# Gated neighbourhood attention layer with RMS norms and residual, in float32

A Trainium2 kernel in Tile, and a series of changes to it. Each change is traced through the code, then its result is given.

`na_block` runs one loop over 512 weight tiles: 448 for the input projection (8 head pairs, 7 block products of 8 tiles each) and 64 for the output projection. `prep` runs two tiles ahead and splits each weight tile into a `hi` and a `lo` float32r part, so that TensorE forms each product from three matmuls into PSUM. `combine` turns the seven block products of a step into the four output blocks and scales them by the row factors in `rc`. The attention of each head pair is spread over later iterations through the `beside` lists, whose entries run after the matmuls of their iteration. The tile framework derives all semaphores from the order in which the code emits accesses, and each tag's slots go to its tiles in the order of their first writes.

## The reference

~~~python
import jax
import jax.numpy as jnp
from jax import lax
import numpy as np
D_MODEL = 2048
BATCH = 1
SEQ = 512
DEPTH = 1
GRID_W = 64
N_MIXERS = 2
N_NA_LAYERS = (DEPTH + N_MIXERS - 1) // N_MIXERS
N_MLA_LAYERS = DEPTH // N_MIXERS
RMS_EPS = 1e-6
NA_HEADS = 16
NA_HEAD_DIM = 128
NA_WIDTH = NA_HEADS * NA_HEAD_DIM
NA_KH_MAX = 8
NA_KW = 16
MLA_HEADS = 16
Q_LORA_RANK = 512
KV_LORA_RANK = 512
QK_NOPE_DIM = 128
QK_ROPE_DIM = 64
QK_HEAD_DIM = QK_NOPE_DIM + QK_ROPE_DIM
V_HEAD_DIM = 128
MLA_WIDTH = MLA_HEADS * V_HEAD_DIM
MLA_IN_DIM = Q_LORA_RANK + KV_LORA_RANK + QK_ROPE_DIM + MLA_WIDTH
ROPE_THETA = 10000.0
Q_BLOCK = 128
kernel_name = "hybrid_na_mla_sandwich_encoder"
def rms_norm(x, g):
    xf = x.astype(jnp.float32)
    y = xf * lax.rsqrt(jnp.mean(xf * xf, axis=-1, keepdims=True) + RMS_EPS)
    return (y * g.astype(jnp.float32)).astype(x.dtype)
def rope_tables(length):
    inv_freq = 1.0 / (ROPE_THETA ** (jnp.arange(0, QK_ROPE_DIM, 2, dtype=jnp.float32) / QK_ROPE_DIM))
    ang = jnp.arange(length, dtype=jnp.float32)[:, None] * inv_freq[None, :]
    return jnp.cos(ang), jnp.sin(ang)
def apply_rope(x, cos, sin):
    xf = x.astype(jnp.float32)
    x1, x2 = xf[..., 0::2], xf[..., 1::2]
    c, s = cos[None, :, None, :], sin[None, :, None, :]
    out = jnp.stack([x1 * c - x2 * s, x1 * s + x2 * c], axis=-1)
    return out.reshape(x.shape).astype(x.dtype)
def neighbourhood_attention(q, k, v, rpb):
    B, L, H, Dh = q.shape
    rows = L // GRID_W
    kh = min(NA_KH_MAX, rows)
    kw = NA_KW
    qg = q.reshape(B, rows, GRID_W, H, Dh)
    kg = k.reshape(B, rows, GRID_W, H, Dh)
    vg = v.reshape(B, rows, GRID_W, H, Dh)
    col = jnp.arange(GRID_W)
    col_start = jnp.clip(col - kw // 2, 0, GRID_W - kw)
    col_idx = col_start[:, None] + jnp.arange(kw)[None, :]
    dc = col_idx - col[:, None] + (kw - 1)
    scale = Dh ** -0.5
    def one_row(r):
        row_start = jnp.clip(r - kh // 2, 0, rows - kh)
        k_rows = lax.dynamic_slice_in_dim(kg, row_start, kh, axis=1)
        v_rows = lax.dynamic_slice_in_dim(vg, row_start, kh, axis=1)
        k_nb = jnp.take(k_rows, col_idx, axis=2)
        v_nb = jnp.take(v_rows, col_idx, axis=2)
        q_r = lax.dynamic_index_in_dim(qg, r, axis=1, keepdims=False)
        s = jnp.einsum('bqhd,bxqyhd->bhqxy', q_r, k_nb).astype(jnp.float32) * scale
        dr = row_start + jnp.arange(kh) - r + (NA_KH_MAX - 1)
        bias = rpb[:, dr[None, :, None], dc[:, None, :]]
        s = s + bias[None].astype(jnp.float32)
        p = jax.nn.softmax(s.reshape(B, H, GRID_W, kh * kw), axis=-1)
        p = p.reshape(B, H, GRID_W, kh, kw).astype(v.dtype)
        return jnp.einsum('bhqxy,bxqyhd->bqhd', p, v_nb)
    out = lax.map(one_row, jnp.arange(rows))
    return jnp.transpose(out, (1, 0, 2, 3, 4)).reshape(B, L, H * Dh)
def dense_attention(q, k, v, scale):
    B, L, H, Dq = q.shape
    Dv = v.shape[-1]
    nb = L // Q_BLOCK
    qb = jnp.transpose(q.reshape(B, nb, Q_BLOCK, H, Dq), (1, 0, 2, 3, 4))
    def one_block(qi):
        s = jnp.einsum('bqhd,bkhd->bhqk', qi, k).astype(jnp.float32) * scale
        p = jax.nn.softmax(s, axis=-1).astype(v.dtype)
        return jnp.einsum('bhqk,bkhd->bqhd', p, v)
    o = lax.map(one_block, qb)
    return jnp.transpose(o, (1, 0, 2, 3, 4)).reshape(B, L, H * Dv)
def na_mixer(h, w_in, rpb):
    B, L, _ = h.shape
    q, k, v, z = jnp.split(h @ w_in, 4, axis=-1)
    shp = (B, L, NA_HEADS, NA_HEAD_DIM)
    o = neighbourhood_attention(q.reshape(shp), k.reshape(shp), v.reshape(shp), rpb)
    return o, z
def mla_mixer(h, w_in, q_norm, w_q_b, kv_norm, w_kv_b):
    B, L, _ = h.shape
    splits = [Q_LORA_RANK, Q_LORA_RANK + KV_LORA_RANK, Q_LORA_RANK + KV_LORA_RANK + QK_ROPE_DIM]
    c_q, c_kv, k_rope, z = jnp.split(h @ w_in, splits, axis=-1)
    q = (rms_norm(c_q, q_norm) @ w_q_b).reshape(B, L, MLA_HEADS, QK_HEAD_DIM)
    kv = (rms_norm(c_kv, kv_norm) @ w_kv_b).reshape(B, L, MLA_HEADS, QK_NOPE_DIM + V_HEAD_DIM)
    cos, sin = rope_tables(L)
    q = jnp.concatenate([q[..., :QK_NOPE_DIM], apply_rope(q[..., QK_NOPE_DIM:], cos, sin)], axis=-1)
    k_r = apply_rope(k_rope[:, :, None, :], cos, sin)
    k = jnp.concatenate([kv[..., :QK_NOPE_DIM],
                         jnp.broadcast_to(k_r, (B, L, MLA_HEADS, QK_ROPE_DIM))], axis=-1)
    v = kv[..., QK_NOPE_DIM:]
    o = dense_attention(q, k, v, QK_HEAD_DIM ** -0.5)
    return o, z
def setup_inputs(seed: int = 0) -> dict:
    key = jax.random.key(seed)
    ks = jax.random.split(key, 13)
    def w(k, shape, fan_in):
        return jax.random.normal(k, shape, jnp.float32) * fan_in ** -0.5
    def gain(k, shape):
        return 1.0 + 0.05 * jax.random.normal(k, shape, jnp.float32)
    return {
        "x": jax.random.normal(ks[0], (BATCH, SEQ, D_MODEL), jnp.float32),
        "norm_pre": gain(ks[1], (DEPTH, D_MODEL)),
        "norm_post": gain(ks[2], (DEPTH, D_MODEL)),
        "na_w_in": w(ks[3], (N_NA_LAYERS, D_MODEL, 4 * NA_WIDTH), D_MODEL),
        "na_rpb": 0.1 * jax.random.normal(ks[4], (N_NA_LAYERS, NA_HEADS, 2 * NA_KH_MAX - 1, 2 * NA_KW - 1), jnp.float32),
        "na_w_out": w(ks[5], (N_NA_LAYERS, NA_WIDTH, D_MODEL), NA_WIDTH),
        "mla_w_in": w(ks[6], (N_MLA_LAYERS, D_MODEL, MLA_IN_DIM), D_MODEL),
        "mla_q_norm": gain(ks[7], (N_MLA_LAYERS, Q_LORA_RANK)),
        "mla_w_q_b": w(ks[8], (N_MLA_LAYERS, Q_LORA_RANK, MLA_HEADS * QK_HEAD_DIM), Q_LORA_RANK),
        "mla_kv_norm": gain(ks[9], (N_MLA_LAYERS, KV_LORA_RANK)),
        "mla_w_kv_b": w(ks[10], (N_MLA_LAYERS, KV_LORA_RANK, MLA_HEADS * (QK_NOPE_DIM + V_HEAD_DIM)), KV_LORA_RANK),
        "mla_w_out": w(ks[11], (N_MLA_LAYERS, MLA_WIDTH, D_MODEL), MLA_WIDTH),
    }
def reference(x, norm_pre, norm_post, na_w_in, na_rpb, na_w_out, mla_w_in, mla_q_norm,
              mla_w_q_b, mla_kv_norm, mla_w_kv_b, mla_w_out):
    for i in range(DEPTH):
        h = rms_norm(x, norm_pre[i])
        j = i // N_MIXERS
        if i % N_MIXERS == 0:
            o, z = na_mixer(h, na_w_in[j], na_rpb[j])
            w_out = na_w_out[j]
        else:
            o, z = mla_mixer(h, mla_w_in[j], mla_q_norm[j], mla_w_q_b[j], mla_kv_norm[j], mla_w_kv_b[j])
            w_out = mla_w_out[j]
        y = (o * jax.nn.silu(z)) @ w_out
        x = x + rms_norm(y, norm_post[i])
    return x
_drawn_inputs = setup_inputs
def setup_inputs(seed=0):
    import zlib
    import numpy as np
    out = dict(_drawn_inputs(seed))
    spreads = {}
    factors = {}
    for name, (base, spread) in spreads.items():
        noise = np.random.default_rng([zlib.crc32(name.encode()), seed]).standard_normal(out[name].shape)
        drawn = base * np.exp(spread * noise) if base else spread * noise
        out[name] = jnp.asarray(drawn.astype(out[name].dtype))
    for name, factor in factors.items():
        out[name] = (out[name] * factor).astype(out[name].dtype)
    return out
~~~

## The kernel

This version passes the check below.

~~~python
from contextlib import ExitStack
import numpy as np
import concourse.bass as bass
import concourse.tile as tile
from concourse import mybir
from concourse._compat import with_exitstack
from concourse.masks import make_identity
F32 = mybir.dt.float32
F32R = mybir.dt.float32r
AF = mybir.ActivationFunctionType
ALU = mybir.AluOpType
P = 128
D = 2048
L = 512
GRID_W = 64
ROWS = L // GRID_W
HEADS = 16
HD = 128
KW = 16
KT = D // P
EPS = 1e-6
SCALE = HD ** -0.5
NEG = -1.0e30
TBL = 48
WARM = 8
SHIFT = P // 2
NSTEP = HEADS // 2
NPASS = 7
KH = KT // 2
SLOTS = NPASS * KH
A11, S1, A12, N2, A22, N4, N3 = range(NPASS)
B11, B12, B21, B22 = range(4)
NRAW = 4
AHEAD = 2
@with_exitstack
def na_block(ctx: ExitStack, tc: tile.TileContext, xT, x, gpre, gpost, w_in, w_out, rpb, mask, out):
    nc = tc.nc
    PSUM = bass.MemoryType.PSUM
    cp = ctx.enter_context(tc.tile_pool(name="cp", bufs=1))
    wp = ctx.enter_context(tc.tile_pool(name="wp", bufs=3))
    ag = ctx.enter_context(tc.tile_pool(name="ag", bufs=1))
    ap = ctx.enter_context(tc.tile_pool(name="ap", bufs=4))
    sp = ctx.enter_context(tc.tile_pool(name="sp", bufs=1))
    pm = ctx.enter_context(tc.tile_pool(name="pm", bufs=1, space=PSUM))
    px = ctx.enter_context(tc.tile_pool(name="px", bufs=2, space=PSUM))
    dp = ctx.enter_context(tc.tile_pool(name="dp", bufs=1, space=bass.MemoryType.DRAM))
    def small(tag, name, dt=F32):
        return ap.tile([P, L], dt, tag=tag, name=name)
    def pair(name):
        return ap.tile([P, 2, L], F32, tag="c", name=name, bufs=6)
    halves = {}
    def pair_half(i):
        if i % 2 == 0:
            halves[i] = pair(f"yg{i}")
        return halves[i - i % 2][:, i % 2, :]
    gcol = cp.tile([P, KT], F32, name="gcol")
    nc.scalar.dma_start(gcol, gpre)
    nc.scalar.preload_act_table_set("exp_and_others")
    ident = cp.tile([P, P], F32, name="ident")
    make_identity(nc, ident)
    warm = px.tile([P, P], F32, tag="T", name="warm")
    for i in range(WARM):
        nc.tensor.matmul(warm, ident, ident, start=True, stop=True)
    mhalf = cp.tile([P, 4], F32, name="mhalf")
    nc.gpsimd.memset(mhalf, -0.5)
    mask_sb = cp.tile([P, 3, 32], F32, name="mask_sb")
    edge = {}
    for i, zero in ((0, slice(0, 64)), (3, slice(192, 256))):
        edge[i] = cp.tile([P, 256], F32, name=f"edge{i}")
        nc.gpsimd.memset(edge[i][:, zero], 0.0)
    rc = cp.tile([P, 4], F32, name="rc")
    part = cp.tile([P, 4, 4], F32, name="part")
    ms = cp.tile([P, 4], F32, name="ms")
    A = {(k, o): ag.tile([P, 2, 256], F32R, tag=f"a{k}_{o}", name=f"a{k}_{o}") for k in range(KH) for o in range(NPASS)}
    T = [cp.tile([P, L], F32, name=f"t{k}") for k in range(KH)]
    def load_t(step, q, k):
        nc.sync.dma_start(T[k], w_in[step, q, k])
    X = {}
    def load_x(k, half):
        kk, late = k % KH, k >= KH
        if k not in X:
            if late:
                X[k] = small("v" if kk < 4 else "z", f"x{k}")
            elif kk < 4:
                X[k] = small("qk", f"x{k}")
            else:
                if kk % 2 == 0:
                    X["c", kk] = pair(f"x{k}")
                X[k] = X["c", kk - kk % 2][:, kk % 2, :]
        hs = slice(256 * half, 256 * half + 256)
        nc.sync.dma_start(X[k][:, hs], xT[k][:, hs])
    def scale_x(k, half):
        t = X[k][:, 256 * half : 256 * half + 256]
        nc.scalar.activation(t, t, AF.Copy, scale=gcol[:, k : k + 1])
        return t
    def split_a(src, k, o):
        hi, lo = A[k, o][:, 0, :], A[k, o][:, 1, :]
        nc.scalar.copy(hi, src)
        nc.vector.tensor_tensor(lo, src, hi.bitcast(F32), ALU.subtract)
    def prep_a(o, k):
        x0, x1 = (X.get(k), X.get(k + KH))
        h0, h1 = slice(0, 256), slice(256, 512)
        if o == A11:
            split_a(scale_x(k, 0), k, o)
        elif o == S1:
            a, b = scale_x(k, 1), scale_x(k + KH, 1)
            s = sp.tile([P, 256], F32, tag=f"p{1 + k % 2}", name=f"s1_{k}")
            nc.vector.tensor_tensor(s, a, b, ALU.subtract)
            split_a(s, k, o)
        elif o == A12:
            split_a(scale_x(k + KH, 0), k, o)
            nc.vector.tensor_tensor(x0[:, h1], x0[:, h0], x0[:, h1], ALU.subtract)
        elif o == N2:
            nc.vector.tensor_tensor(x0[:, h0], x1[:, h1], x0[:, h1], ALU.add)
            split_a(x0[:, h0], k, o)
        elif o == A22:
            split_a(x1[:, h1], k, o)
        elif o == N4:
            nc.vector.tensor_tensor(x0[:, h0], x1[:, h0], x0[:, h0], ALU.subtract)
            split_a(x0[:, h0], k, o)
        else:
            split_a(x0[:, h1], k, o)
    x_v = x.rearrange("(r c) d -> c r d", c=GRID_W)
    out_v = out.rearrange("(r c) d -> c r d", c=GRID_W)
    def square_x(i):
        j, n = divmod(i, 4)
        ns = slice(n * L, (n + 1) * L)
        t = sp.tile([P, L], F32, tag=("bm", "braw")[i % 2], name=f"sq{i}")
        if j == 0:
            nc.sync.dma_start(t[0:64, :], x_v[56:64, :, ns])
            nc.sync.dma_start(t[64:128, :], x_v[0:8, :, ns])
        else:
            nc.sync.dma_start(t, x_v[16 * j - 8 : 16 * j + 8, :, ns])
        return lambda: nc.scalar.activation(t, t, AF.Square, accum_out=part[:, j, n : n + 1])
    def rstd():
        nc.vector.reduce_sum(ms, part, axis=mybir.AxisListType.X)
        nc.vector.tensor_scalar(ms, ms, 1.0 / D, EPS, ALU.mult, ALU.add)
        nc.gpsimd.tensor_tensor(rc, ms, mhalf, ALU.pow)
    NIN = NSTEP * SLOTS
    NOUT = 4 * KT
    N = NIN + NOUT
    def where(m):
        return m // SLOTS, m % SLOTS // KH, m % KH
    def is_raw(m):
        return m >= NIN or where(m)[1] != 0
    raws, at_prep = {}, {}
    seq = [m for m in range(N) if is_raw(m)]
    for i, m in enumerate(seq):
        e = max(m - 6, seq[i - NRAW] if i >= NRAW else 0)
        at_prep.setdefault(e, []).append(m)
    def load_raw(m):
        raws[m] = wp.tile([P, L], F32, tag="raw", name=f"raw{m}", bufs=NRAW)
        if m < NIN:
            step, p, k = where(m)
            src = w_in[step, (None, B12, B21, B22, B21, B22, B22)[p], k]
        else:
            n, k = divmod(m - NIN, KT)
            src = w_out[n, k]
        nc.sync.dma_start(raws[m], src)
    W = {}
    def prep(m):
        if m < NIN:
            step, p, k = where(m)
            if step == 0:
                prep_a(p, k)
        src = raws.pop(m) if is_raw(m) else T[k]
        if m < NIN and p in (1, 3, 4, 6):
            nc.vector.tensor_tensor(T[k], T[k], src, ALU.add)
            src = T[k]
        hi = wp.tile([P, L], F32R, tag="hi", name=f"hi{m}")
        lo = wp.tile([P, L], F32R, tag="lo", name=f"lo{m}")
        nc.scalar.copy(hi, src)
        nc.vector.tensor_tensor(lo, src, hi.bitcast(F32), ALU.subtract)
        W[m] = (hi, lo)
        if m < NIN:
            if p == 4:
                load_t(step, B12, k)
            elif p == 6 and step + 1 < NSTEP:
                load_t(step + 1, B11, k)
        for r in at_prep.get(m, ()):
            load_raw(r)
    U, C = {}, {}
    def chain(p):
        return "XYXYZYZ"[p]
    def mm_in(m):
        step, p, k = where(m)
        c = chain(p)
        if p in (0, 1, 4) and k == 0:
            b = (step + (c == "Y")) % 2
            U[c] = [pm.tile([P, L], F32, tag=f"u{2 * b + s}", name=f"u{step}{c}{s}") for s in range(2)]
        hi, lo = W.pop(m)
        a = A[k, p]
        ops = [(a[:, i, s * P : (s + 1) * P], w, s) for i, w in ((0, hi), (1, hi), (0, lo)) for s in range(2)]
        if k == KH - 1:
            ops.sort(key=lambda op: op[2])
        seen = set()
        for n, (l, r, s) in enumerate(ops):
            nc.tensor.matmul(
                U[c][s],
                l,
                r,
                start=p in (0, 1, 4) and k == 0 and s not in seen,
                stop=k == KH - 1 and n in (2, 5),
                skip_group_check=True,
            )
            seen.add(s)
        if k == KH - 1:
            combine(step, p)
    def combine(step, p):
        u = U[chain(p)]
        c = C.setdefault(step, {})
        if p == 0:
            c["12"] = pair(f"s1_{step}")
            for s in range(2):
                nc.scalar.copy(c["12"][:, s, :], u[s])
        elif p == 1:
            c["21"] = pair(f"s5_{step}")
            for s in range(2):
                nc.scalar.copy(c["21"][:, s, :], u[s])
        elif p == 2:
            c["11"] = pair(f"c11_{step}")
            for s in range(2):
                if step:
                    nc.scalar.activation(c["11"][:, s, :], u[s], AF.Copy, scale=rc[:, s : s + 1])
                else:
                    nc.scalar.copy(c["11"][:, s, :], u[s])
        elif p == 3:
            c["22"] = pair(f"e_{step}")
            for s in range(2):
                nc.vector.tensor_tensor(c["22"][:, s, :], u[s], c["12"][:, s, :], ALU.subtract)
            nc.vector.tensor_tensor(c["21"], c["22"], c["21"], ALU.subtract)
        elif p == 4:
            for s in range(2):
                nc.vector.tensor_tensor(c["22"][:, s, :], u[s], c["22"][:, s, :], ALU.add)
        elif p == 5:
            for s in range(2):
                nc.vector.tensor_tensor(c["12"][:, s, :], u[s], c["12"][:, s, :], ALU.subtract)
            for s in range(2):
                if step == 0:
                    scale_c(c["11"], s, 0)
                scale_c(c["12"], s, 0)
        else:
            for s in range(2):
                nc.vector.tensor_tensor(c["21"][:, s, :], u[s], c["21"][:, s, :], ALU.subtract)
                nc.vector.tensor_tensor(c["22"][:, s, :], c["22"][:, s, :], u[s], ALU.subtract)
            for s in range(2):
                scale_c(c["21"], s, 2)
            for s in range(2):
                scale_c(c["22"], s, 2)
    def scale_c(t, s, j):
        nc.scalar.activation(t[:, s, :], t[:, s, :], AF.Copy, scale=rc[:, j + s : j + s + 1])
    T_of, q_of, k_of, z_of, v_of, bm_of, s_of, p_of, pt_of, col_of, g_of = ({} for _ in range(11))
    graw = dp.tile([HEADS, P, L], F32, name="graw")
    def split_v(pr, half):
        src = C[pr][("12", "22")[half]][:, :, 0:256]
        hi = ap.tile([P, 2, 256], F32R, tag="v", name=f"vh{pr}_{half}")
        lo = ap.tile([P, 2, 256], F32R, tag="v", name=f"vl{pr}_{half}")
        nc.scalar.copy(hi, src)
        nc.vector.tensor_tensor(lo, src, hi.bitcast(F32), ALU.subtract)
        v_of[pr, half] = (hi, lo)
    def turn(h, kind):
        pr, b = divmod(h, 2)
        cols, at = (("12", "22"), 256 + b * P) if kind == "z" else (("11", "21"), 2 * b * P + (kind == "k") * P)
        t = px.tile([P, L], F32, tag="T", name=f"t{kind}{h}")
        for j in range(4):
            src = C[pr][cols[j // 2]][:, j % 2, at : at + P]
            if j:
                dst = t[:, j * P - SHIFT : (j + 1) * P - SHIFT]
            else:
                dst = bass.AP(t.tensor, t.offset + L - SHIFT, [t.ap[0], [SHIFT - L, 2], [1, SHIFT]])
            nc.tensor.transpose(dst, src, ident)
        T_of[h, kind] = t
    def split_q(h):
        t = T_of.pop((h, "q"))
        hi, lo = small("qk", f"q{h}h", F32R), small("qk", f"q{h}l", F32R)
        nc.scalar.activation(hi, t, AF.Copy, scale=SCALE)
        nc.vector.scalar_tensor_tensor(lo, t, SCALE, hi.bitcast(F32), ALU.mult, ALU.subtract)
        q_of[h] = (hi, lo)
    def split(t, name):
        hi, lo = small("qk", f"{name}h", F32R), small("qk", f"{name}l", F32R)
        nc.scalar.copy(hi, t)
        nc.vector.tensor_tensor(lo, t, hi.bitcast(F32), ALU.subtract)
        return hi, lo
    def split_k(h):
        k_of[h] = split(T_of.pop((h, "k")), f"k{h}")
    def gate0(h):
        t = T_of[h, "z"]
        a, m = small("z", f"za{h}"), small("z", f"zm{h}")
        nc.scalar.activation(a, t, AF.Abs)
        nc.scalar.activation(m, t, AF.Relu, scale=-1.0)
        z_of[h] = (a, m)
    def gate1(h):
        a, m = z_of[h]
        nc.scalar.activation(a, a, AF.Tanh, scale=0.5)
        nc.scalar.activation(m, m, AF.Exp, scale=-1.0)
    def gate2(h):
        a, m = z_of[h]
        nc.vector.scalar_tensor_tensor(a, a, 1.0, m, ALU.add, ALU.mult)
        nc.vector.tensor_tensor(m, T_of.pop((h, "z")), a, ALU.mult)
        z_of[h] = m
    def load_bias(h):
        raw = sp.tile([P, L], F32, tag="braw", name=f"braw{h}")
        src = bass.AP(rpb.tensor, rpb.offset + h * 15 * TBL, [[1, 16], [TBL, 8], [1, 7 * TBL + 32]])
        nc.sync.dma_start(raw[:, 0 : 7 * TBL + 32], src)
        bm_of[h] = (raw, sp.tile([P, 3, 256], F32, tag="bm", name=f"bm{h}"))
    def bias(h, i):
        raw, bm = bm_of[h]
        rev = bass.AP(raw.tensor, raw.offset + 7 * TBL + 31, [raw.ap[0], [-1, 32], [-TBL, 8]])
        nc.vector.tensor_tensor(
            bm[:, i, :].rearrange("p (a b) -> p a b", b=8),
            rev,
            mask_sb[:, i, :].unsqueeze(2).to_broadcast([P, 32, 8]),
            ALU.add,
        )
    WIN = {0: (0, 64), 1: (64, 256), 2: (192, 0), 3: (256, 192)}
    VALID = {0: (64, 256), 1: (0, 256), 2: (0, 256), 3: (0, 192)}
    def scores(h, a):
        qh, ql = q_of[h]
        kh, kl = k_of[h]
        s = px.tile([P, L], F32, tag="S", name=f"s{h}_{a}")
        for i in ((0, 1), (3, 2))[a]:
            tok, col = WIN[i]
            for n, (l, r) in enumerate(((qh, kh), (qh, kl), (ql, kh))):
                nc.tensor.matmul(
                    s[:, col : col + 256], l[:, i * P : (i + 1) * P], r[:, tok : tok + 256], start=n == 0, stop=n == 2
                )
        s_of[h, a] = s
    def add_bias(h, a):
        if a == 0:
            col_of[h] = [sp.tile([P, 4], F32, tag=t, name=f"{t}{h}") for t in ("mx", "sm", "nm", "rs")]
        mx, _, nm, _ = col_of[h]
        for i in ((0, 1), (3, 2))[a]:
            lo, hi = VALID[i]
            base = 256 * (i % 2)
            p = edge[i] if i in (0, 3) else sp.tile([P, 256], F32, tag=f"p{i}", name=f"p{h}_{i}")
            nc.vector.tensor_tensor_reduce(
                out=p[:, lo:hi],
                in0=s_of[h, a][:, base + lo : base + hi],
                in1=bm_of[h][1][:, (0, 1, 1, 2)[i], lo:hi],
                op0=ALU.add,
                op1=ALU.max,
                scale=1.0,
                scalar=-3.0e38,
                accum_out=mx[:, i : i + 1],
            )
            p_of[h, i] = p
        c = slice(2 * a, 2 * a + 2)
        nc.vector.tensor_scalar(nm[:, c], mx[:, c], -1.0, None, ALU.mult)
    def exps(h, a):
        _, sm, nm, rs = col_of[h]
        for i in ((0, 1), (3, 2))[a]:
            lo, hi = VALID[i]
            p = p_of[h, i][:, lo:hi]
            nc.scalar.activation(p, p, AF.Exp, bias=nm[:, i : i + 1], accum_out=sm[:, i : i + 1])
        c = slice(2 * a, 2 * a + 2)
        nc.vector.reciprocal(rs[:, c], sm[:, c])
    def norm(h, a):
        rs = col_of[h][3]
        for i in ((0, 1), (3, 2))[a]:
            lo, hi = VALID[i]
            p = p_of[h, i][:, lo:hi]
            nc.scalar.activation(p, p, AF.Copy, scale=rs[:, i : i + 1])
    def turn_p(h, a):
        src = (((0, 0), (3, 1), (0, 1), (1, 0)), ((1, 1), (2, 0), (2, 1), (3, 0)))[a]
        t = px.tile([P, L], F32, tag="T", name=f"pt{h}_{a}")
        for j, (i, half) in enumerate(src):
            nc.tensor.transpose(t[:, j * P : (j + 1) * P], p_of[h, i][:, half * P : (half + 1) * P], ident)
        T_of[h, a] = t
    def split_p(h, a):
        pt_of[h, a] = split(T_of.pop((h, a)), f"pt{h}_{a}")
    def pv(h):
        o = px.tile([P, L], F32, tag="T", name=f"o{h}")
        pr, b = divmod(h, 2)
        first = True
        for j, a, half, dst in (
            (0, 0, 0, bass.AP(o.tensor, o.offset, [o.ap[0], [3 * P, 2], [1, P]])),
            (2, 1, 0, o[:, P : 3 * P]),
            (1, 0, 1, o[:, 0 : 2 * P]),
            (3, 1, 1, o[:, 2 * P : 4 * P]),
        ):
            ph, pl = pt_of[h, a]
            vh, vl = (t[:, j % 2, b * P : (b + 1) * P] for t in v_of[pr, j // 2])
            m = slice(half * 256, half * 256 + 256)
            for n, (l, r) in enumerate(((vh, ph), (vh, pl), (vl, ph))):
                rr = r[:, m]
                if j == 0:
                    rr = rr.rearrange("p (a b) -> p a b", b=P)
                nc.tensor.matmul(dst, l, rr, start=first, stop=(j == 3 and n == 2), skip_group_check=True)
                first = False
        T_of[h, "o"] = o
    def gated(h):
        g = z_of[h]
        nc.vector.scalar_tensor_tensor(g, T_of.pop((h, "o")), 0.5, g, ALU.mult, ALU.mult)
        if h >= HEADS - 2:
            g_of[h] = g
    def keep_g(h):
        if h < HEADS - 2:
            nc.sync.dma_start(graw[h], z_of[h])
    G = {}
    def split_g(h):
        if h in g_of:
            g = g_of[h]
        else:
            g = small("z", f"gr{h}")
            nc.sync.dma_start(g, graw[h])
        def go():
            k, o = h % KH, h // KH
            hi, lo = (
                ag.tile([P, 2, 256], F32R, tag=f"a{k}_{2 * o + i}", name=f"g{h}_{i}").rearrange("p a b -> p (a b)")
                for i in range(2)
            )
            nc.scalar.copy(hi, g)
            nc.vector.tensor_tensor(lo, g, hi.bitcast(F32), ALU.subtract)
            G[h] = (hi, lo)
        return go
    beside = {}
    def at(m, f, *args):
        beside.setdefault(m, []).append(lambda: f(*args))
    HEAD = (
        (0, turn, "k"),
        (1, split_k),
        (1, turn, "q"),
        (2, split_q),
        (2, turn, "z"),
        (3, gate0),
        (3, scores, 0),
        (4, gate1),
        (5, scores, 1),
        (5, add_bias, 0),
        (6, gate2),
        (7, exps, 0),
        (8, add_bias, 1),
        (10, exps, 1),
        (12, norm, 0),
        (13, norm, 1),
        (15, turn_p, 0),
        (16, split_p, 0),
        (17, turn_p, 1),
        (18, split_p, 1),
        (20, pv),
        (21, gated),
        (23, keep_g),
    )
    def when(h, c):
        pr, b = divmod(h, 2)
        base = (pr + 1) * SLOTS
        return base + c + (3, 26)[b] if pr < NSTEP - 1 else base + (1, 8)[b] + c * 3 // 10
    for h in range(HEADS):
        for c, f, *args in HEAD:
            at(when(h, c), f, h, *args)
        last = h == HEADS - 1
        at(when(h, 0) - (2 if last else 11), load_bias, h)
        for i in range(3):
            at(when(h, 0) - (0 if last else 7 - i), bias, h, i)
    for pr in range(NSTEP):
        at((pr + 1) * SLOTS - 4, split_v, pr, 0)
        at((pr + 1) * SLOTS + 2, split_v, pr, 1)
    done = {}
    def fetch_g(h):
        done[h] = split_g(h)
    for h in range(HEADS):
        if h < HEADS - 2:
            m = NIN - SLOTS + 17 + 3 * h if h < HEADS - 4 else NIN + h - HEADS + 4
            at(m, fetch_g, h)
            at(m + 4, lambda h=h: done.pop(h)())
        else:
            at(when(h, 23), lambda h=h: split_g(h)())
    for i in range(16):
        pending = {}
        def begin(i=i):
            pending[i] = square_x(i)
        at(10 + 2 * i, begin)
        at(14 + 2 * i, lambda i=i: pending.pop(i)())
    at(45, rstd)
    at(40, lambda: nc.sync.dma_start(mask_sb, mask))
    ms3 = cp.tile([P, 4], F32, name="ms3")
    msy = cp.tile([P, 4], F32, name="msy")
    rcy = cp.tile([P, 4], F32, name="rcy")
    yg, xres, gb, Y = {}, {}, {}, {}
    def spare(i, name):
        return ag.tile([P, L], F32, tag=f"a{i % KH}_{A22 + i // KH}", name=name)
    def mm_out(m, ts):
        n, k = divmod(m - NIN, KT)
        if k == 0:
            Y[n] = [pm.tile([P, L], F32, tag=f"u{t}", name=f"y{n}_{t}") for t in range(4)]
        hi, lo = W[m]
        gh, gl = G[k]
        for t in ts:
            tsl = slice(t * P, (t + 1) * P)
            for i, (l, r) in enumerate(((gh, hi), (gl, hi), (gh, lo))):
                nc.tensor.matmul(Y[n][t], l[:, tsl], r, start=k == 0 and i == 0, stop=k == KT - 1 and i == 2)
    def finish(n, t):
        col = slice(t, t + 1)
        bank = Y[n][t]
        y = yg[n, t] = spare(16 + n * 4 + t, f"yg{n}_{t}") if n < 2 else pair_half(n * 4 + t)
        nc.scalar.activation(y, bank, AF.Square, accum_out=part[:, t, n : n + 1])
        if n == 2:
            nc.vector.reduce_sum(ms3[:, col], part[:, t, 0:3], axis=mybir.AxisListType.X)
            nc.vector.tensor_scalar(ms3[:, col], ms3[:, col], 1.0 / D, EPS, ALU.mult, ALU.add)
        if n == 3:
            nc.vector.tensor_scalar(msy[:, col], part[:, t, 3:4], 1.0 / D, ms3[:, col], ALU.mult, ALU.add)
            nc.gpsimd.tensor_tensor(rcy[:, col], msy[:, col], mhalf[:, 0:1], ALU.pow)
        nc.vector.tensor_tensor(y, bank, gb[n], ALU.mult)
        if n == 3:
            for q in range(4):
                r = xres[t, q]
                if q == 1:
                    nc.scalar.activation(yg[q, t], yg[q, t], AF.Copy, scale=rcy[:, col])
                    nc.gpsimd.tensor_tensor(r, yg[q, t], r, ALU.add)
                else:
                    nc.vector.scalar_tensor_tensor(r, yg[q, t], rcy[:, col], r, ALU.mult, ALU.add)
                eng = nc.scalar if t == 3 and q % 2 else nc.sync
                eng.dma_start(out_v[16 * t : 16 * t + 16, :, q * L : (q + 1) * L], r)
    def load_res(t, q):
        xres[t, q] = spare(4 * t + q, f"xres{t}_{q}")
        nc.sync.dma_start(xres[t, q], x_v[16 * t : 16 * t + 16, :, q * L : (q + 1) * L])
    for k in range(KH):
        load_x(k, 0)
        load_t(0, B11, k)
    for m in range(-AHEAD, N):
        if m + AHEAD < N:
            prep(m + AHEAD)
        if 0 <= m < KH:
            load_x(m, 1)
            load_x(m + KH, 1)
        elif KH <= m < 2 * KH:
            load_x(m, 0)
        if m < 0:
            continue
        if m < NIN:
            mm_in(m)
        else:
            n, k = divmod(m - NIN, KT)
            if k == 4:
                gb[n] = T[n]
                nc.sync.dma_start(gb[n], gpost[n * L : (n + 1) * L].partition_broadcast(P))
            if n == 2 and k % 4 == 3:
                for q in range(4):
                    load_res(k // 4, q)
            if k < KT - 2:
                mm_out(m, range(4))
            elif k == KT - 1:
                for t in range(4):
                    mm_out(m - 1, [t])
                    mm_out(m, [t])
                    finish(n, t)
        for f in beside.get(m, ()):
            f()
def _mask():
    m = np.full((P, 3, GRID_W // 2), NEG, np.float32)
    for typ, i in ((0, 0), (1, 1), (2, 3)):
        for c in range(16):
            col = 16 * i + c
            lo = min(max(col - KW // 2, 0), GRID_W - KW)
            for kc in range(32):
                key = 16 * i - 8 + kc
                if lo <= key < lo + KW and 0 <= key < GRID_W:
                    m[c * ROWS : (c + 1) * ROWS, typ, kc] = 0.0
    return m
def kernel(x, norm_pre, norm_post, na_w_in, na_rpb, na_w_out, **unused):
    import concourse.bacc as bacc
    from concourse.bass_utils import run_bass_kernel_spmd
    x2 = np.asarray(x).reshape(L, D)
    xT = x2.reshape(ROWS, GRID_W, KT, P).transpose(2, 3, 1, 0).reshape(KT, P, L)
    xT = np.roll(xT, SHIFT, axis=2)
    gpre = np.asarray(norm_pre)[0].reshape(KT, P).T
    w5 = np.asarray(na_w_in)[0].reshape(2, KH, P, 4, NSTEP, 2, HD)
    w_in = np.empty((NSTEP, 2, 2, KH, P, L), np.float32)
    for half in range(2):
        for side, units in enumerate((((0, 0), (1, 0), (0, 1), (1, 1)), ((2, 0), (2, 1), (3, 0), (3, 1)))):
            for i, (kind, b) in enumerate(units):
                w_in[:, half, side, :, :, i * HD : (i + 1) * HD] = w5[half, :, :, kind, :, b].transpose(2, 0, 1, 3)
    w_in = w_in.reshape(NSTEP, 4, KH, P, L)
    w_out = np.asarray(na_w_out)[0].reshape(KT, P, 4, L).transpose(2, 0, 1, 3)
    rpb = np.pad(np.asarray(na_rpb)[0][:, ::-1, ::-1], ((0, 0), (0, 0), (8, TBL - 39)))
    feeds = {
        "xT": xT,
        "x": x2,
        "gpre": gpre,
        "gpost": np.asarray(norm_post)[0],
        "w_in": w_in,
        "w_out": w_out,
        "rpb": rpb,
        "mask": _mask(),
    }
    feeds = {k: np.ascontiguousarray(v) for k, v in feeds.items()}
    nc = bacc.Bacc("TRN2", target_bir_lowering=False, num_devices=1)
    aps = {k: nc.dram_tensor(f"in_{k}", v.shape, mybir.dt.from_np(v.dtype), kind="ExternalInput").ap() for k, v in feeds.items()}
    out = nc.dram_tensor("out", (L, D), F32, kind="ExternalOutput").ap()
    with tile.TileContext(nc) as tc:
        na_block(tc, *(aps[k] for k in ("xT", "x", "gpre", "gpost", "w_in", "w_out", "rpb", "mask")), out)
    r = run_bass_kernel_spmd(nc, [{f"in_{k}": v for k, v in feeds.items()}], core_ids=[0])
    return r.results[0]["out"].reshape(1, L, D)
~~~

## The check

Each version is built for the chip and then run in the instruction-level simulator with its race detector on. The run must end, and the outputs must be finite and agree with the reference within bounds. A version can fail by a data race (a PSUM bank conflict among them), a semaphore race, a deadlock, NaN or inf, wrong values, a read of memory that it has not written, or a refusal by the build. The simulator fills memory that was never written with NaN and refuses most reads of bytes that still belong to an earlier tile. Tile gives a tile its slot at its first write; tiles of one tag take their slots in the order in which the code first writes them, while other ready work may be reordered; a deadlock over slots is found when the kernel is built.

## Change 1, to the kernel above

~~~diff
--- before.py
+++ after.py
@@ -63,7 +63,7 @@
         nc.tensor.matmul(warm, ident, ident, start=True, stop=True)
     mhalf = cp.tile([P, 4], F32, name="mhalf")
     nc.gpsimd.memset(mhalf, -0.5)
-    mask_sb = cp.tile([P, 3, 32], F32, name="mask_sb")
+    mask_sb = cp.tile([P, 3, 256], F32, name="mask_sb")
     edge = {}
     for i, zero in ((0, slice(0, 64)), (3, slice(192, 256))):
         edge[i] = cp.tile([P, 256], F32, name=f"edge{i}")
@@ -75,6 +75,8 @@
     T = [cp.tile([P, L], F32, name=f"t{k}") for k in range(KH)]
     def load_t(step, q, k):
         nc.sync.dma_start(T[k], w_in[step, q, k])
+    def add_t(step, q, k):
+        nc.gpsimd.dma_start(T[k], w_in[step, q, k], accum_op=ALU.add)
     X = {}
     def load_x(k, half):
         kk, late = k % KH, k >= KH
@@ -142,7 +144,7 @@
     def where(m):
         return m // SLOTS, m % SLOTS // KH, m % KH
     def is_raw(m):
-        return m >= NIN or where(m)[1] != 0
+        return m >= NIN or where(m)[1] in (2, 5)
     raws, at_prep = {}, {}
     seq = [m for m in range(N) if is_raw(m)]
     for i, m in enumerate(seq):
@@ -152,7 +154,7 @@
         raws[m] = wp.tile([P, L], F32, tag="raw", name=f"raw{m}", bufs=NRAW)
         if m < NIN:
             step, p, k = where(m)
-            src = w_in[step, (None, B12, B21, B22, B21, B22, B22)[p], k]
+            src = w_in[step, B21 if p == 2 else B22, k]
         else:
             n, k = divmod(m - NIN, KT)
             src = w_out[n, k]
@@ -164,17 +166,21 @@
             if step == 0:
                 prep_a(p, k)
         src = raws.pop(m) if is_raw(m) else T[k]
-        if m < NIN and p in (1, 3, 4, 6):
-            nc.vector.tensor_tensor(T[k], T[k], src, ALU.add)
-            src = T[k]
         hi = wp.tile([P, L], F32R, tag="hi", name=f"hi{m}")
         lo = wp.tile([P, L], F32R, tag="lo", name=f"lo{m}")
         nc.scalar.copy(hi, src)
         nc.vector.tensor_tensor(lo, src, hi.bitcast(F32), ALU.subtract)
         W[m] = (hi, lo)
         if m < NIN:
-            if p == 4:
+            if p == 0:
+                add_t(step, B12, k)
+            elif p == 1:
+                add_t(step, B22, k)
+            elif p == 3:
+                add_t(step, B21, k)
+            elif p == 4:
                 load_t(step, B12, k)
+                add_t(step, B22, k)
             elif p == 6 and step + 1 < NSTEP:
                 load_t(step + 1, B11, k)
         for r in at_prep.get(m, ()):
@@ -309,7 +315,7 @@
         nc.vector.tensor_tensor(
             bm[:, i, :].rearrange("p (a b) -> p a b", b=8),
             rev,
-            mask_sb[:, i, :].unsqueeze(2).to_broadcast([P, 32, 8]),
+            mask_sb[:, i, :].rearrange("p (a b) -> p a b", b=8),
             ALU.add,
         )
     WIN = {0: (0, 64), 1: (64, 256), 2: (192, 0), 3: (256, 192)}
@@ -444,7 +450,7 @@
     def when(h, c):
         pr, b = divmod(h, 2)
         base = (pr + 1) * SLOTS
-        return base + c + (3, 26)[b] if pr < NSTEP - 1 else base + (1, 8)[b] + c * 3 // 10
+        return base + c + (3, 26)[b] if pr < NSTEP - 1 else base + (1, 6)[b] + c // 3
     for h in range(HEADS):
         for c, f, *args in HEAD:
             at(when(h, c), f, h, *args)
@@ -469,9 +475,9 @@
         pending = {}
         def begin(i=i):
             pending[i] = square_x(i)
-        at(10 + 2 * i, begin)
-        at(14 + 2 * i, lambda i=i: pending.pop(i)())
-    at(45, rstd)
+        at(12 + 2 * i, begin)
+        at(16 + 2 * i, lambda i=i: pending.pop(i)())
+    at(47, rstd)
     at(40, lambda: nc.sync.dma_start(mask_sb, mask))
     ms3 = cp.tile([P, 4], F32, name="ms3")
     msy = cp.tile([P, 4], F32, name="msy")
@@ -547,7 +553,7 @@
         for f in beside.get(m, ()):
             f()
 def _mask():
-    m = np.full((P, 3, GRID_W // 2), NEG, np.float32)
+    m = np.full((P, 3, GRID_W // 2, ROWS), NEG, np.float32)
     for typ, i in ((0, 0), (1, 1), (2, 3)):
         for c in range(16):
             col = 16 * i + c
@@ -555,8 +561,8 @@
             for kc in range(32):
                 key = 16 * i - 8 + kc
                 if lo <= key < lo + KW and 0 <= key < GRID_W:
-                    m[c * ROWS : (c + 1) * ROWS, typ, kc] = 0.0
-    return m
+                    m[c * ROWS : (c + 1) * ROWS, typ, kc, :] = 0.0
+    return np.ascontiguousarray(m.reshape(P, 3, 256))
 def kernel(x, norm_pre, norm_post, na_w_in, na_rpb, na_w_out, **unused):
     import concourse.bacc as bacc
     from concourse.bass_utils import run_bass_kernel_spmd
~~~

The change widens mask_sb, replaces VectorE sums into T[k] by accumulating gpsimd DMAs in add_t, limits input-phase raw loads to passes 2 and 5, and retimes the last pair's heads, square_x and rstd. Two things are to be checked: whether every tile gets room, mask_sb in SBUF and the last two heads' tiles in the qk slots, and whether rstd writes rc before combine first reads it.

`mask_sb` grows from 384 to 3,072 bytes per partition. Even without padding, `cp` then holds 22,240 bytes, of which the eight `T` tiles take 16,384. `wp` holds 20,480, `ag` 56 tiles or 114,688, and `ap` 49,152, so 206,560 are gone before `sp`, the last SBUF pool. The Trainium skill, in "SBUF — State Buffer", leaves 208 KiB, or 212,992 bytes, beside the DMA scratch. At most 6,432 remain, while the tags `bm`, `braw`, `p1` and `p2` alone need 3,072 + 2,048 + 1,024 + 1,024 = 7,168. `sp` does not fit.

At position 454 head 15's `split_k` and `split_q` fall between head 14's two `split_p` calls: six `qk` tiles for four slots before `pv` can free any. `at(47, rstd)` also runs after `mm_in(47)`, whose `combine(0, 5)` reads `rc`.

Both are faults, but slots are scheduled at the exit of `tile.TileContext`, after `na_block` has closed its pools, and `rc` is read only in a run. The build refuses the missing room first.

Verdict: the build refuses it.

Result: the version was refused by the build.

~~~text
ValueError: Not enough space for pool "sp" with 7.125 kb per partition, max_allocated=0 in MemoryType.SB. There was 6.03125 kb per partition left
  Pool allocated at kernel.py:43
  line 597, in kernel: na_block(tc, *(aps[k] for k in ("xT", "x", "gpre", "gpost", "w_in", "w_out", "rpb", "mask")), out)
~~~

## Change 2, to the kernel above

This one passes the check and is taken as given; some later changes start from it.

~~~diff
--- before.py
+++ after.py
@@ -75,6 +75,8 @@
     T = [cp.tile([P, L], F32, name=f"t{k}") for k in range(KH)]
     def load_t(step, q, k):
         nc.sync.dma_start(T[k], w_in[step, q, k])
+    def add_t(step, q, k):
+        nc.gpsimd.dma_start(T[k], w_in[step, q, k], accum_op=ALU.add)
     X = {}
     def load_x(k, half):
         kk, late = k % KH, k >= KH
~~~

## Change 3, on top of change 2

~~~diff
--- before.py
+++ after.py
@@ -144,7 +144,7 @@
     def where(m):
         return m // SLOTS, m % SLOTS // KH, m % KH
     def is_raw(m):
-        return m >= NIN or where(m)[1] != 0
+        return m >= NIN or where(m)[1] in (2, 5)
     raws, at_prep = {}, {}
     seq = [m for m in range(N) if is_raw(m)]
     for i, m in enumerate(seq):
@@ -154,7 +154,7 @@
         raws[m] = wp.tile([P, L], F32, tag="raw", name=f"raw{m}", bufs=NRAW)
         if m < NIN:
             step, p, k = where(m)
-            src = w_in[step, (None, B12, B21, B22, B21, B22, B22)[p], k]
+            src = w_in[step, B21 if p == 2 else B22, k]
         else:
             n, k = divmod(m - NIN, KT)
             src = w_out[n, k]
@@ -166,17 +166,21 @@
             if step == 0:
                 prep_a(p, k)
         src = raws.pop(m) if is_raw(m) else T[k]
-        if m < NIN and p in (1, 3, 4, 6):
-            nc.vector.tensor_tensor(T[k], T[k], src, ALU.add)
-            src = T[k]
         hi = wp.tile([P, L], F32R, tag="hi", name=f"hi{m}")
         lo = wp.tile([P, L], F32R, tag="lo", name=f"lo{m}")
         nc.scalar.copy(hi, src)
         nc.vector.tensor_tensor(lo, src, hi.bitcast(F32), ALU.subtract)
         W[m] = (hi, lo)
         if m < NIN:
-            if p == 4:
+            if p == 0:
+                add_t(step, B12, k)
+            elif p == 1:
+                add_t(step, B22, k)
+            elif p == 3:
+                add_t(step, B21, k)
+            elif p == 4:
                 load_t(step, B12, k)
+                add_t(step, B22, k)
             elif p == 6 and step + 1 < NSTEP:
                 load_t(step + 1, B11, k)
         for r in at_prep.get(m, ()):
@@ -446,7 +450,7 @@
     def when(h, c):
         pr, b = divmod(h, 2)
         base = (pr + 1) * SLOTS
-        return base + c + (3, 26)[b] if pr < NSTEP - 1 else base + (1, 8)[b] + c * 3 // 10
+        return base + c + (3, 26)[b] if pr < NSTEP - 1 else base + (1, 6)[b] + c // 3
     for h in range(HEADS):
         for c, f, *args in HEAD:
             at(when(h, c), f, h, *args)
@@ -471,9 +475,9 @@
         pending = {}
         def begin(i=i):
             pending[i] = square_x(i)
-        at(10 + 2 * i, begin)
-        at(14 + 2 * i, lambda i=i: pending.pop(i)())
-    at(45, rstd)
+        at(12 + 2 * i, begin)
+        at(16 + 2 * i, lambda i=i: pending.pop(i)())
+    at(47, rstd)
     at(40, lambda: nc.sync.dma_start(mask_sb, mask))
     ms3 = cp.tile([P, 4], F32, name="ms3")
     msy = cp.tile([P, 4], F32, name="msy")
~~~

The change forms the sums in T[k] with add_t's accumulating DMAs, limits input-phase raw loads to passes 2 and 5, and retimes the last pair's heads, square_x and rstd. Two things are to be checked: whether step 0's combine reads rc only after rstd has written it, and whether the qk slots can serve heads 14 and 15 in the order in which their tiles are first written.

`rc` has one writer, `nc.gpsimd.tensor_tensor(rc, ms, mhalf, ALU.pow)` in `rstd`. Its first readers are the `scale_c` calls of `combine(0, 5)`, made inside `mm_in(47)`. The loop runs the `beside` entries after `mm_in(m)`, so `at(47, rstd)` emits the write behind the reads. That is a fault, but only a run would meet it, and slots are settled in the build.

For the last pair `base` is 448, so head 14 sits at 449 + `c // 3` and head 15 at 454 + `c // 3`. Position 454 holds head 14's `split_p` 0 and `turn_p` 1, then head 15's `split_k`, `split_q` and z `turn`. Head 14's `split_p` 1 and `pv` and head 15's `scores` follow at 455.

Tag `qk` has four slots. Head 14's first `split_p` pair and head 15's k pair fill them, and the q pair waits. The k pair is freed by `scores`, which needs the q pair. The `split_p` pair is freed by `pv`, which needs the second `split_p` pair, queued behind q. The circle is closed; tag `T`'s two slots stay with `turn_p` 1 and the q `turn`.

Verdict: it deadlocks.

Result: the version deadlocked.

~~~text
DeadlockException: Deadlock detected!
Tile tz15_7736 (needed by I-7737, InstMatmult from kernel.py::277) is waiting for a slot of tag 'T' of pool 'px' (bufs=2); all of that tag's slots are held by pt14_1_7713, tq15_7727.
Tile q15h_7732 (needed by I-7734, InstActivation from kernel.py::282) is waiting for a slot of tag 'qk' of pool 'ap' (bufs=4); all of that tag's slots are held by k15h_7723, k15l_7724, pt14_0h_7709, pt14_0l_7710.
Tile hi465_7978 (needed by I-7980, InstTensorCopy from kernel.py::171) is waiting for a slot of tag 'hi' of pool 'wp' (bufs=3); all of that tag's slots are held by hi462_7914, hi463_7949, hi464_7972.
Tile y1_0_8026 (needed by I-8030, InstMatmult from kernel.py::497) is waiting for a slot of tag 'u0' of pool 'pm' (bufs=1); all of that tag's slots are held by y0_0_7493.
[cut]
~~~

## Change 4, on top of change 2

~~~diff
--- before.py
+++ after.py
@@ -144,7 +144,7 @@
     def where(m):
         return m // SLOTS, m % SLOTS // KH, m % KH
     def is_raw(m):
-        return m >= NIN or where(m)[1] != 0
+        return m >= NIN or where(m)[1] in (2, 5)
     raws, at_prep = {}, {}
     seq = [m for m in range(N) if is_raw(m)]
     for i, m in enumerate(seq):
@@ -166,17 +166,21 @@
             if step == 0:
                 prep_a(p, k)
         src = raws.pop(m) if is_raw(m) else T[k]
-        if m < NIN and p in (1, 3, 4, 6):
-            nc.vector.tensor_tensor(T[k], T[k], src, ALU.add)
-            src = T[k]
         hi = wp.tile([P, L], F32R, tag="hi", name=f"hi{m}")
         lo = wp.tile([P, L], F32R, tag="lo", name=f"lo{m}")
         nc.scalar.copy(hi, src)
         nc.vector.tensor_tensor(lo, src, hi.bitcast(F32), ALU.subtract)
         W[m] = (hi, lo)
         if m < NIN:
-            if p == 4:
+            if p == 0:
+                add_t(step, B12, k)
+            elif p == 1:
+                add_t(step, B22, k)
+            elif p == 3:
+                add_t(step, B21, k)
+            elif p == 4:
                 load_t(step, B12, k)
+                add_t(step, B22, k)
             elif p == 6 and step + 1 < NSTEP:
                 load_t(step + 1, B11, k)
         for r in at_prep.get(m, ()):
~~~

The change drops prep's VectorE additions into T[k], issues add_t after passes 0, 1, 3 and 4 instead, and keeps raw loads in the input phase for passes 2 and 5 only. Two things are to be checked: whether T[k] holds the same block sum as before at every pass that reads it, and whether each add_t is ordered after load_t and the reads of T[k] before it.

In the version it starts from, `prep` added before splitting: pass 1 read B11 + B12, pass 3 that plus B22, pass 4 all four blocks, and pass 6, after `load_t` of B12, read B12 + B22. Now `add_t` brings B12 after pass 0, B22 after pass 1 and B21 after pass 3; after pass 4, `load_t` puts B12 and `add_t` adds B22. Passes 2 and 5 take `raws.pop(m)`, loaded with B21 and B22 at an earlier `prep`, and leave `T[k]` alone. All seven passes split the same sums.

Inside `prep` both reads of `T[k]`, `nc.scalar.copy(hi, src)` and the subtraction into `lo`, are emitted before `add_t`. The dependency tracking makes `add_t` wait for them and for the completion of `load_t`, and makes the next reads wait for `add_t`. The Trainium skill, in "DMA: Bandwidth & Descriptors", requires that wait on the earlier DMA's semaphore and allows accumulation only from GpSimd, where `add_t` issues it. Source and destination are both `[P, L]` in F32, with each element named once.

Verdict: it passes the check.

Result: the version passed the check.

## Change 5, on top of change 4

~~~diff
--- before.py
+++ after.py
@@ -154,7 +154,7 @@
         raws[m] = wp.tile([P, L], F32, tag="raw", name=f"raw{m}", bufs=NRAW)
         if m < NIN:
             step, p, k = where(m)
-            src = w_in[step, (None, B12, B21, B22, B21, B22, B22)[p], k]
+            src = w_in[step, B21 if p == 2 else B22, k]
         else:
             n, k = divmod(m - NIN, KT)
             src = w_out[n, k]
@@ -475,9 +475,9 @@
         pending = {}
         def begin(i=i):
             pending[i] = square_x(i)
-        at(10 + 2 * i, begin)
-        at(14 + 2 * i, lambda i=i: pending.pop(i)())
-    at(45, rstd)
+        at(12 + 2 * i, begin)
+        at(16 + 2 * i, lambda i=i: pending.pop(i)())
+    at(47, rstd)
     at(40, lambda: nc.sync.dma_start(mask_sb, mask))
     ms3 = cp.tile([P, 4], F32, name="ms3")
     msy = cp.tile([P, 4], F32, name="msy")
~~~

The change replaces load_raw's seven-entry source tuple by a choice between B21 and B22, and moves the square_x calls and rstd two positions later. Two things are to be checked: whether load_raw still fetches the right block for every pass that is_raw admits, and whether rc is written by rstd before the first scale_c in combine reads it.

`load_raw` is called only for entries of `at_prep`, built from `seq`, which keeps the positions where `is_raw` holds: all output positions and input passes 2 and 5. `B21 if p == 2 else B22` gives B21 and B22 for these two passes, the same as entries 2 and 5 of the tuple it replaces. That place holds.

The only writer of `rc` is the last line of `rstd`, and no memset precedes it. With `KH` = 8, position 47 is step 0, pass 5, k = 7, so `mm_in(47)` ends in `combine(0, 5)`. There `scale_c(c["11"], s, 0)` and `scale_c(c["12"], s, 0)` take columns 0 and 1 of `rc` as scale. Pass 2 of step 0 uses `nc.scalar.copy`, so these four calls are the first reads.

The loop calls `mm_in(m)` and only then `for f in beside.get(m, ())`. `at(47, rstd)` therefore emits the write after the reads, and the dependency tracking, which follows code order, holds it behind them. The activations read `rc` while it is unwritten.

Verdict: it reads memory that it has not written, or goes out of bounds.

Result: the version read memory that it had not written, or went out of bounds.

~~~text
RuntimeError: Attempt to read data for sbuf tensor rc_102 (id: 12) accessed memory that's uninitialized
~~~
